# Division of the second modulation (scale2/shift2 applied to the transposed rows, into h2_T) between the scalar and vector engines

A Trainium2 kernel in raw Bass, reviewed for correctness before it was run.

## The reference

~~~python
import math
import jax, jax.numpy as jnp
from jax import lax
import numpy as np
D_MODEL = 2048
BATCH = 1
SEQ = 256
DEPTH = 1
CHUNK = 64
EPS = 1e-6
ATTN_WIDTH = D_MODEL // 2
HEAD_DIM = 64
N_Q_HEADS = ATTN_WIDTH // HEAD_DIM
N_KV_HEADS = max(1, N_Q_HEADS // 8)
Q_PER_KV = N_Q_HEADS // N_KV_HEADS
WINDOW = 128
WINDOW_CHUNKS = max(1, WINDOW // CHUNK)
KEY_BLOCK = WINDOW_CHUNKS * CHUNK
RET_WIDTH = D_MODEL - ATTN_WIDTH
RET_HEAD_DIM = 256
N_RET_HEADS = RET_WIDTH // RET_HEAD_DIM
D_FF = 4 * D_MODEL
KV_WIDTH = N_KV_HEADS * HEAD_DIM
IN_COLS = ATTN_WIDTH + 2 * KV_WIDTH + 4 * RET_WIDTH
N_MOD = 6
kernel_name = "hybrid_swa_sink_retention_block"
def _alibi_slopes(n_heads):
    return np.array([2.0 ** (-8.0 * (h + 1) / n_heads) for h in range(n_heads)], dtype=np.float32)
def _retention_log_gammas(n_heads):
    return np.log(1.0 - 2.0 ** (-5.0 - np.arange(n_heads, dtype=np.float64))).astype(np.float32)
def rmsnorm(x, g):
    xf = x.astype(jnp.float32)
    y = xf * lax.rsqrt(jnp.mean(xf * xf, axis=-1, keepdims=True) + EPS)
    return (y * g.astype(jnp.float32)).astype(x.dtype)
def modulate(h, shift, scale):
    return h * (1.0 + scale[:, None, :]) + shift[:, None, :]
def _band(t, n_chunks):
    parts = []
    for w in range(WINDOW_CHUNKS - 1, -1, -1):
        shifted = jnp.pad(t, ((0, 0), (w, 0), (0, 0), (0, 0), (0, 0)))[:, :n_chunks]
        parts.append(shifted)
    return jnp.concatenate(parts, axis=2)
def sliding_window_attention(q, k, v, sinks):
    b, t = q.shape[0], q.shape[1]
    n_chunks = t // CHUNK
    qc = q.reshape(b, n_chunks, CHUNK, N_KV_HEADS, Q_PER_KV, HEAD_DIM)
    kb = _band(k.reshape(b, n_chunks, CHUNK, N_KV_HEADS, HEAD_DIM), n_chunks)
    vb = _band(v.reshape(b, n_chunks, CHUNK, N_KV_HEADS, HEAD_DIM), n_chunks)
    scores = jnp.einsum('bcqhgd,bckhd->bchgqk', qc, kb).astype(jnp.float32) * (HEAD_DIM ** -0.5)
    q_pos = (WINDOW_CHUNKS - 1) * CHUNK + np.arange(CHUNK)
    k_pos = np.arange(KEY_BLOCK)
    dist = jnp.asarray(np.abs(q_pos[:, None] - k_pos[None, :]).astype(np.float32))
    slopes = jnp.asarray(_alibi_slopes(N_Q_HEADS)).reshape(N_KV_HEADS, Q_PER_KV)
    scores = scores - slopes[:, :, None, None] * dist
    key_chunk = jnp.arange(n_chunks)[:, None] - (WINDOW_CHUNKS - 1) + jnp.asarray(k_pos // CHUNK)[None, :]
    valid = (key_chunk >= 0)[None, :, None, None, None, :]
    scores = jnp.where(valid, scores, jnp.float32(-1e30))
    s = sinks.astype(jnp.float32).reshape(N_KV_HEADS, Q_PER_KV)[None, None, :, :, None, None]
    m = jnp.maximum(jnp.max(scores, axis=-1, keepdims=True), s)
    p = jnp.exp(scores - m)
    probs = p / (jnp.sum(p, axis=-1, keepdims=True) + jnp.exp(s - m))
    out = jnp.einsum('bchgqk,bckhd->bcqhgd', probs.astype(v.dtype), vb)
    return out.reshape(b, t, N_Q_HEADS * HEAD_DIM)
def retention(q, k, v):
    b, t = q.shape[0], q.shape[1]
    n_chunks = t // CHUNK
    f32 = jnp.float32
    def to_chunks(a):
        return a.astype(f32).reshape(b, n_chunks, CHUNK, N_RET_HEADS, RET_HEAD_DIM).transpose(1, 0, 3, 2, 4)
    qc, kc, vc = to_chunks(q), to_chunks(k) * (RET_HEAD_DIM ** -0.5), to_chunks(v)
    log_g = jnp.asarray(_retention_log_gammas(N_RET_HEADS))
    idx = jnp.arange(CHUNK, dtype=f32)
    intra_decay = jnp.exp(log_g[:, None, None] * jnp.abs(idx[:, None] - idx[None, :]))
    cross_decay = jnp.exp(log_g[:, None] * (idx + 1.0))
    state_decay = jnp.exp(log_g[:, None] * (CHUNK - 1.0 - idx))
    chunk_decay = jnp.exp(log_g * CHUNK)
    def step(state, xs):
        qi, ki, vi = xs
        a = jnp.einsum('bhqd,bhkd->bhqk', qi, ki) * intra_decay[None]
        o = jnp.einsum('bhqk,bhkv->bhqv', a, vi)
        o = o + jnp.einsum('bhqd,bhdv->bhqv', qi, state) * cross_decay[None, :, :, None]
        state = state * chunk_decay[None, :, None, None] + jnp.einsum(
            'bhkd,bhkv->bhdv', ki * state_decay[None, :, :, None], vi)
        return state, o
    s0 = jnp.zeros((b, N_RET_HEADS, RET_HEAD_DIM, RET_HEAD_DIM), f32)
    _, outs = lax.scan(step, s0, (qc, kc, vc))
    return outs.transpose(1, 0, 3, 2, 4).reshape(b, t, N_RET_HEADS, RET_HEAD_DIM)
def head_group_norm(y, g):
    mu = jnp.mean(y, axis=-1, keepdims=True)
    var = jnp.mean(jnp.square(y - mu), axis=-1, keepdims=True)
    yn = (y - mu) * lax.rsqrt(var + EPS)
    return yn.reshape(y.shape[0], y.shape[1], -1) * g.astype(jnp.float32)
def setup_inputs(seed: int = 0) -> dict:
    key = jax.random.key(seed)
    ks = jax.random.split(key, 16)
    f32 = jnp.float32
    nrm = lambda k, shape, s: jax.random.normal(k, shape, f32) * s
    return {
        "x": nrm(ks[0], (BATCH, SEQ, D_MODEL), 1.0),
        "c": nrm(ks[1], (BATCH, D_MODEL), 1.0),
        "w_ada": nrm(ks[2], (DEPTH, D_MODEL, N_MOD * D_MODEL), 0.5 * D_MODEL ** -0.5),
        "b_ada": nrm(ks[3], (DEPTH, N_MOD * D_MODEL), 0.01),
        "g_mix": 1.0 + nrm(ks[4], (DEPTH, D_MODEL), 0.02),
        "w_in": nrm(ks[5], (DEPTH, D_MODEL, IN_COLS), D_MODEL ** -0.5),
        "beta_attn": 1.0 + nrm(ks[6], (DEPTH, ATTN_WIDTH), 0.02),
        "sinks": nrm(ks[7], (DEPTH, N_Q_HEADS), 1.0),
        "g_ret": 1.0 + nrm(ks[8], (DEPTH, RET_WIDTH), 0.02),
        "w_out": nrm(ks[9], (DEPTH, D_MODEL, D_MODEL), D_MODEL ** -0.5),
        "g_ffn": 1.0 + nrm(ks[10], (DEPTH, D_MODEL), 0.02),
        "w1": nrm(ks[11], (DEPTH, D_MODEL, D_FF), D_MODEL ** -0.5),
        "w2": nrm(ks[12], (DEPTH, D_FF, D_MODEL), D_FF ** -0.5),
        "g_final": 1.0 + nrm(ks[13], (D_MODEL,), 0.02),
    }
def reference(x, c, w_ada, b_ada, g_mix, w_in, beta_attn, sinks, g_ret, w_out, g_ffn, w1, w2, g_final):
    b, t, _ = x.shape
    for layer in range(DEPTH):
        mod = c @ w_ada[layer] + b_ada[layer]
        sh1, sc1, gt1, sh2, sc2, gt2 = jnp.split(mod, N_MOD, axis=-1)
        h = modulate(rmsnorm(x, g_mix[layer]), sh1, sc1)
        proj = h @ w_in[layer]
        cuts = np.cumsum([ATTN_WIDTH, KV_WIDTH, KV_WIDTH, RET_WIDTH, RET_WIDTH, RET_WIDTH])
        qa, ka, va, qr, kr, vr, gr = jnp.split(proj, cuts, axis=-1)
        ya = sliding_window_attention(
            qa.reshape(b, t, N_Q_HEADS, HEAD_DIM),
            ka.reshape(b, t, N_KV_HEADS, HEAD_DIM),
            va.reshape(b, t, N_KV_HEADS, HEAD_DIM),
            sinks[layer]) * beta_attn[layer]
        yr = retention(qr.reshape(b, t, N_RET_HEADS, RET_HEAD_DIM),
                       kr.reshape(b, t, N_RET_HEADS, RET_HEAD_DIM),
                       vr.reshape(b, t, N_RET_HEADS, RET_HEAD_DIM))
        yr = (jax.nn.silu(gr.astype(jnp.float32)) * head_group_norm(yr, g_ret[layer])).astype(x.dtype)
        y = jnp.concatenate([ya.astype(x.dtype), yr], axis=-1) @ w_out[layer]
        x = x + gt1[:, None, :] * y
        h2 = modulate(rmsnorm(x, g_ffn[layer]), sh2, sc2)
        f = jnp.square(jax.nn.relu(h2 @ w1[layer])) @ w2[layer]
        x = x + gt2[:, None, :] * f
    return rmsnorm(x, g_final)
_drawn_inputs = setup_inputs
def setup_inputs(seed=0):
    import zlib
    import numpy as np
    out = dict(_drawn_inputs(seed))
    spreads = {}
    factors = {'b_ada': 2.878,
     'g_mix': 5.408,
     'beta_attn': 25.723,
     'sinks': 8.0,
     'g_ret': 38.336,
     'g_ffn': 18.901,
     'g_final': 7.88}
    for name, (base, spread) in spreads.items():
        noise = np.random.default_rng([zlib.crc32(name.encode()), seed]).standard_normal(out[name].shape)
        drawn = base * np.exp(spread * noise) if base else spread * noise
        out[name] = __import__('jax').numpy.asarray(drawn.astype(out[name].dtype))
    for name, factor in factors.items():
        out[name] = (out[name] * factor).astype(out[name].dtype)
    return out
~~~

## The kernel before

This version failed with a data race:

~~~text
RaceCondition: Single-core race (core 0)
READ(small_79) without proper synchronization with prior op WRITE(small_79) which is DVE instruction #352, but this READ is only synchronized with DVE instructions through #350.
Prior Instruction I-6432 : DVE TensorScalarPtr out=[dt.float32@small_79_set+96:[[348, 128], [1, 16]]] in=[dt.float32@ps_set+1536:[[2048, 128], [1, 16]], 1, dt.float32@small_79_set+16:[[348, 128], [1, 16]]] op0=AluOpType.add reverse0=False op1=AluOpType.mult reverse1=False apply_transpose=False is_tensor_scalar_addr=False is_scalar_tensor_tensor=True is_tensor_tensor_scan=False negate_second_output=False  update:S[mod_ready]++1
Current Instruction I-6436 : DVE TensorScalarPtr wait:S[turned]>=9 out=[dt.float32@h2_T_58_set+256:[[4096, 128], [1, 256]]] in=[dt.float32@ps_set+256:[[2048, 128], [1, 256]], dt.float32@small_79_set+97:[[348, 128], [1, 1]], dt.float32@small_79_set+113:[[348, 128], [1, 1]]] op0=AluOpType.mult reverse0=False op1=AluOpType.add reverse1=False apply_transpose=False is_tensor_scalar_addr=False is_scalar_tensor_tensor=False is_tensor_tensor_scan=False negate_second_output=False  update:S[h_ready]++1
~~~

Parts that the change does not touch are left out, as marked.

~~~python
from contextlib import ExitStack
import numpy as np
import concourse.bass as bass
from concourse import mybir
F32 = mybir.dt.float32
F32R = mybir.dt.float32r
ACT = mybir.ActivationFunctionType
ALU = mybir.AluOpType
AX_X = mybir.AxisListType.X
P = 128
D = 2048
T = 256
TT = T // P
KT = D // P
CHUNK = 64
HEAD = 64
KV_COLS = 128
ATTN = D // 2
RET_HEAD = 256
RET_HEADS = (D - ATTN) // RET_HEAD
PAIRS = ATTN // P
FF = 4 * D
EPS = 1e-6
G = 2048
STAGES = 4
SLOTS = 6
FEAT_COLS = 256
TOK_COLS = 512
STRIPS = D // TOK_COLS
# ... lines 30 to 35 left out
HALF = KT // 2
# ... lines 37 to 42 left out
JOBS = w_in_jobs(0, []) + w_in_jobs(HALF, [("tok", VR0 + TOK_COLS, 0, KT)])
JOBS += [("out_attn", TOK_COLS * n, 0, HALF) for n in range(STRIPS)]
JOBS += [("out_ret", TOK_COLS * n, HALF, HALF) for n in range(STRIPS)]
J_B = len(w_in_jobs(0, []))
J_BQ, J_BGR = J_B + 1, J_B + 8
J_OA = J_BGR + 3
J_V = next(j for j, job in enumerate(JOBS) if job[1:] == (VR0 + TOK_COLS, 0, KT))
J_OR = J_OA + STRIPS
J_MLP = J_OR + STRIPS
OPEN = 4
N_GROUPS = [2] + [nk // (8 if kind == "feat" else 4) for kind, _, _, nk in JOBS[1:]]
GROUPS = [(j, q) for q in range(2) for j in range(OPEN)] + [(j, q) for j in range(OPEN, len(JOBS)) for q in range(N_GROUPS[j])]
FIRST = [GROUPS.index((j, 0)) for j in range(len(JOBS))]
LAST_GROUP = [GROUPS.index((j, N_GROUPS[j] - 1)) for j in range(len(JOBS))]
G_B, G_OA = FIRST[J_B], FIRST[J_OA]
SUPER = FF // D
G_MLP = len(GROUPS)
F_JOBS = D // FEAT_COLS
T_GROUPS = 4
SH1, SC1, GT1, SH2, SC2, GT2 = (n * D for n in range(6))
MOD_UNITS = [(GT1, 1), (SC2, 0), (GT2, 1)]
ACC_OF = (None, 0, 1, 1, 0)
PRE = 5 * KT
BIASES = (None, 32, 32, 48, 48)
CHUNKS = [(0, 2), (2, 2), (4, 2), (6, 2), (8, 2), (10, 2), (12, 4)]
SEGMENTS = [(0, 4), (4, 4), (8, 8)]
CHUNKS_BEFORE = [0, 2, 4, 7]
# ... lines 70 to 74 left out
ITEMS = [("tile", n) for n in range(KT)]
# ... lines 76 to 81 left out
ITEM_OF_GROUP = [i for i, item in enumerate(ITEMS) if item[0] == "group"]
ITEM_OF_TILE = [i for i, item in enumerate(ITEMS) if item[0] == "tile"]
ITEM_OF_ROW = [i for i, item in enumerate(ITEMS) if item[0] == "row"]
READY = [max(0, i + 1 - KT) for i in range(len(ITEMS))]
FILLS = [sum(i % SLOTS == slot for i in range(len(ITEMS))) for slot in range(SLOTS)]
V_MIX, V_FFN, V_BETA, V_GRET, V_C = 0, 16, 32, 40, 48
def key_count(t):
    return P * (t + 1)
def build(nc, x, c, w_ada, b_ada, g_mix, w_in, beta_attn, sinks, g_ret, w_out, g_ffn, w1, w2,
          g_final, consts, decay_in, out):
    with ExitStack() as ctx:
# ... lines 93 to 100 left out
        def sem(name):
            return ctx.enter_context(nc.semaphore(name))
# ... lines 103 to 111 left out
        rows = sb("rows", [P, TOK_COLS], F32, y_at + 8192)
        h2_T = sb("h2_T", [P, KT, T], F32, y_at)
        hid_hl = sb("hid_hl", [P, KT, 2 * T], F32R, y_at)
        stage_at = region(48)
# ... lines 116 to 139 left out
        vec_T = small[:, 0:64]
        scale1, shift1, scale2, shift2 = (small[:, 64 + 16 * n:80 + 16 * n] for n in range(4))
        sink4 = small[:, 128:160]
        nsink4 = small[:, 160:192]
# ... lines 144 to 162 left out
        ps_job = ctx.enter_context(nc.psum_tensor("ps_job", [P, 4, 512], F32))
        ps = ctx.enter_context(nc.psum_tensor("ps", [P, 4, 512], F32))
# ... lines 165 to 176 left out
        vec_turned, vec_ready, mod_summed, mod_ready = map(sem, ("vec_turned", "vec_ready", "mod_summed", "mod_ready"))
        squares, normed, turned, turned_out = map(sem, ("squares", "normed", "turned", "turned_out"))
        h_ready, mod_hi, act_ready = map(sem, ("h_ready", "mod_hi", "act_ready"))
        kv_spread, kv_ready, scaled_keys = map(sem, ("kv_spread", "kv_ready", "scaled_keys"))
        scores_done, logits_ready, exp_done, probs_ready = map(sem, ("scores_done", "logits_ready", "exp_done", "probs_ready"))
# ... lines 182 to 367 left out
        def _(act):
# ... lines 369 to 384 left out
            def copy_normed(rounds):
                for r in rounds:
                    act.wait_ge(turned, r + 1)
                    nc.scalar.activation(xn_T[:, 2 * r:2 * r + 2, :], ps[:, r % 4, :].rearrange("p (k n) -> p k n", k=2),
                                         ACT.Copy).then_inc(turned_out, 1)
# ... lines 390 to 401 left out
            def modulate(k0, n):
                for k in range(k0, k0 + n):
                    nc.scalar.activation(xn_T[:, k, :], xn_T[:, k, :], ACT.Identity,
                                         bias=shift1[:, k:k + 1], scale=scale1[:, k:k + 1]).then_inc(h_ready, 1)
            def modulated_head(k0, n):
                act.wait_ge(h_ready, k0 + n)
                nc.scalar.activation(act_hl[:, k0:k0 + n, 0:T], xn_T[:, k0:k0 + n, :], ACT.Copy).then_inc(mod_hi, 1)
            static_group(0)
# ... lines 410 to 456 left out
                    for e in range(2):
                        s = slice(at + e * nk, at + (e + 1) * nk)
                        i = 2 * t + e
                        nc.scalar.activation(probs[b % 2][:, s], probs[b % 2][:, s], ACT.Exp, bias=nmax[:, i:i + 1], accum_out=p_sum[:, i:i + 1]).then_inc(exp_done, 1)
                nc.scalar.activation(p_sink, d_sink, ACT.Exp).then_inc(exp_done, 1)
            def normalise(b):
                act.wait_ge(inv_ready, b + 1)
                for t in range(TT):
                    nk, at = key_count(t), 256 * t
                    for e in range(2):
                        s = slice(at + e * nk, at + (e + 1) * nk)
                        last = nc.scalar.activation(probs[b % 2][:, s], probs[b % 2][:, s], ACT.Copy, scale=p_inv[:, 2 * t + e:2 * t + e + 1])
                last.then_inc(probs_ready, 1)
            def copy_probs_T(b):
                act.wait_ge(probs_turned, b + 1)
                if b:
                    act.wait_ge(pv_done, b)
                nc.scalar.activation(probs_T[:, 256:768], ps[:, 2, :], ACT.Copy).then_inc(probs_T_ready, 1)
                nc.scalar.activation(probs_T[:, 0:256], ps[:, 3, 0:256], ACT.Copy).then_inc(probs_T_ready, 1)
            def attention_head(b):
                act.wait_ge(pv_done, b + 1)
                if b == 0:
                    act.wait_ge(group_used, G_B)
                nc.scalar.activation(act_hl[:, b, 0:T], ps[:, 3, 256:512], ACT.Copy, scale=vec_T[:, V_BETA + b:V_BETA + b + 1]).then_inc(att_hi, 1)
            def retention_head(h):
                act.wait_ge(ret_turned, h + 1)
                if h == 0:
                    act.wait_ge(group_used, G_OA)
                for e in range(2):
                    k = 2 * h + e
                    nc.scalar.activation(act_hl[:, PAIRS + k, 0:T], ps[:, h, e * T:(e + 1) * T], ACT.Copy,
                                         scale=vec_T[:, V_GRET + k:V_GRET + k + 1]).then_inc(ret_hi, 1)
            for g, (j, q) in enumerate(GROUPS):
                if g >= 2:
                    static_group(g)
                if pair_at(g, 5) is not None:
                    normalise(pair_at(g, 5))
                if g - 2 in LAST_GROUP[:J_B]:
                    keep_half(LAST_GROUP.index(g - 2))
                if g - 2 in LAST_GROUP[J_OA:J_OR]:
                    keep_attn_part(LAST_GROUP.index(g - 2))
                if g - 2 == LAST_GROUP[J_V]:
                    act.wait_ge(evacuated, J_V)
                    act.wait_ge(group_used, LAST_GROUP[J_V] + 1)
                    nc.scalar.activation(result_of(J_V), psum_of(J_V), ACT.Copy).then_inc(evacuated, 1)
                if g == OPEN:
                    modulate_segment(1)
                if g == G_B:
                    modulate_segment(2)
                if g == G_B + 3:
                    act.wait_ge(kv_spread, 2)
                    nc.scalar.activation(k_dup[:, :, :], ps[:, 0, :].rearrange("p (k n) -> p k n", k=2), ACT.Copy,
                                         scale=float(HEAD) ** -0.5).then_inc(scaled_keys, 1)
                if pair_at(g, 8) is not None:
                    attention_head(pair_at(g, 8))
                if pair_at(g, 4) is not None:
                    exps(pair_at(g, 4))
                if pair_at(g, 7) is not None:
                    copy_probs_T(pair_at(g, 7))
                if g in (LAST_GROUP[J_BGR] + 3, LAST_GROUP[J_BGR + 1] + 3):
                    n = (g - LAST_GROUP[J_BGR] - 3) // 2
                    act.wait_ge(evacuated, J_BGR + n + 1)
                    cols = slice(n * TOK_COLS, (n + 1) * TOK_COLS)
                    nc.scalar.activation(gate[:, :, cols], gate[:, :, cols], ACT.Silu).then_inc(gate_silu, 1)
                if g == G_OA + 4:
                    root(gn_std, gn_var, 2)
                if g in (G_OA + 6, G_OA + 7):
                    retention_head(2 * (g - G_OA - 6))
                    retention_head(2 * (g - G_OA - 6) + 1)
                if j > J_OR and q == 1:
                    row_squares(j - 1 - J_OR, v_ret[:, 0, 0, :])
                if j >= J_OR and q == 1:
                    copy_gate(j - J_OR, j - J_OR + 1)
            static_group(G_MLP)
            row_squares(STRIPS - 1, v_ret[:, 0, 0, :], 3)
            static_group(G_MLP + 1)
            act.wait_ge(mod_ready, 5)
            for k in range(KT):
                if k % 2 == 0:
                    act.wait_ge(turned, 8 + k // 2 + 1)
                if k == 1:
                    continue
                nc.scalar.activation(h2_T[:, k, :], ps[:, (k // 2) % 4, (k % 2) * T:(k % 2 + 1) * T], ACT.Identity,
                                     bias=shift2[:, k:k + 1], scale=scale2[:, k:k + 1]).then_inc(h_ready, 1)
            def fills(g0, u):
                return FILLS[u % STAGES] + (g0 - G_MLP + u) // STAGES + 1
            def hidden_cross(n, used, pair):
                if isinstance(n, int) and n == 0:
                    act.wait_ge(x_updated, TT * STRIPS)
                else:
                    act.wait_ge(hid_ready, n)
                copy_cross(used, pair)
            def hidden_head(n, k0):
                act.wait_ge(hid_f32, n + 1)
                nc.scalar.activation(hid_hl[:, bass.ds(k0, 2), 0:T], tmp[:, :, :], ACT.Copy).then_inc(hid_hi, 1)
            PB = J_MLP % 2
            def w1_first(n0, g0, fill0, after_w2):
                for u in range(4):
                    if u >= 2 or after_w2:
                        round_group(g0 + u, u % STAGES, u % 2, fill0(u))
                    if u == 2:
                        hidden_cross(n0, g0 + 2, PB)
                    if u == 3:
                        hidden_head(n0, 0)
            def w1_two(n0, g0, fill0, m):
                for u in range(4):
                    jj, q = u // 2, u % 2
                    round_group(g0 + 4 + u + m * 4, u % STAGES, q, fill0(u) + 1 + m)
                    if q == 0:
                        hidden_cross(n0 + 1 + jj + m * 2, g0 + 4 + 2 * jj + m * 4, (PB + 1 + jj) % 2)
                    else:
                        hidden_head(n0 + 1 + jj + m * 2, m * 4 + 2 + 2 * jj)
            def w1_rest(n0, g0, fill0):
                with act.Fori(0, F_JOBS // 2 - 1) as m:
                    w1_two(n0, g0, fill0, m)
            w1_first(0, G_MLP, lambda u: fills(G_MLP, u), False)
            w1_rest(0, G_MLP, lambda u: fills(G_MLP, u))
            def w2_block(g0, fill0, n_last, last):
                for jj in range(STRIPS - 1 if last else STRIPS):
                    for q in range(T_GROUPS):
                        u = 4 * jj + q
                        round_group(g0 + u, u % STAGES, u % 2, fill0(q) + jj)
                        if jj == 0 and q == 0:
                            hidden_cross(n_last, g0, (PB + 1) % 2)
                        if jj == 0 and q == 1:
                            hidden_head(n_last, KT - 2)
                        if last and jj > 0 and q == 1:
                            row_squares(jj - 1, gate_rows[:, 0, 0:512])
                        if last and q == 2:
                            if jj == 0:
                                act.wait_ge(hid_ready, n_last + 1)
                            copy_gate(jj, STRIPS + jj + 1)
            def last_strip(g0, fill0):
                for q in range(T_GROUPS):
                    act.wait_ge(stage_full[q % STAGES], 16 * (fill0(q) + STRIPS - 1))
                    act.wait_ge(group_used, strip_free(g0, q))
                    nc.scalar.activation(strip_weights(q)[0], stage[:, q % STAGES, :], ACT.Copy).then_inc(hi_ready, 1)
                row_squares(STRIPS - 2, gate_rows[:, 0, 0:512])
                copy_gate(STRIPS - 1, 2 * STRIPS)
            with act.Fori(0, SUPER - 1) as s:
                g0 = G_MLP + 16 + s * 32
                w2_block(g0, lambda q: fills(G_MLP + 16, q) + s * 8, 7 + s * 8, False)
                g1 = G_MLP + 32 + s * 32
                fill1 = lambda u: fills(G_MLP + 32, u) + s * 8
                n1 = 8 + s * 8
                w1_first(n1, g1, fill1, True)
                w1_rest(n1, g1, fill1)
            gl = G_MLP + 16 + 32 * (SUPER - 1)
            w2_block(gl, lambda q: fills(gl, q), 8 * SUPER - 1, True)
            last_strip(gl, lambda q: fills(gl, q))
            row_squares(STRIPS - 1, gate_rows[:, 0, 0:512], 4)
            act.wait_ge(normed, 3)
            act.wait_ge(gained, STRIPS - 1)
            nc.scalar.activation(f_acc[:, 1, 0:D // 2], f_acc[:, 1, 0:D // 2], ACT.Copy, scale=rstd[:, 1:2]).then_inc(act_out, 1)
            act.wait_ge(act_out, 1)
            act.dma_start(out_v[:, 1, 0:D // 2], f_acc[:, 1, 0:D // 2]).then_inc(out_stored, 16)
        @block.tensor
        def _(pe):
            pe.wait_ge(vec_loaded, 80)
            pe.wait_ge(cst_loaded, 16)
            nc.tensor.transpose(ps[:, 0, 0:64], vec_rows[:, :], ident[0:64, 0:64]).then_inc(vec_turned, 1)
            def turn_normed(rounds):
                for r in rounds:
# ... lines 620 to 623 left out
                    for e in range(2):
                        for t in range(TT):
                            k = 2 * r + e
                            last = nc.tensor.matmul(ps[:, r % 4, e * T + t * P:e * T + (t + 1) * P], x_sb[:, t, k * P:(k + 1) * P],
                                                    diag[:, t, :], start=True, stop=True)
                    last.then_inc(turned, 1)
            def sum_early(k):
                item = ITEM_OF_TILE[k]
# ... lines 632 to 651 left out
            def turn_second(r):
                pe.wait_ge(x_normed, r // 2 + 1)
                if r >= 4:
                    pe.wait_ge(h_ready, KT + 2 * (r - 4) + 2)
                for e in range(2):
                    for t in range(TT):
                        k = 2 * r + e
                        last = nc.tensor.transpose(ps[:, r % 4, e * T + t * P:e * T + (t + 1) * P], xn2[:, t, k * P:(k + 1) * P], ident)
                last.then_inc(turned, 1)
            def sum_mod(a, bank, col):
                for k in range(KT):
# ... lines 663 to 873 left out
            PB = J_MLP % 2
# ... lines 875 to 948 left out
        def _(dve):
# ... lines 950 to 957 left out
            def sum_tile(n):
# ... lines 959 to 964 left out
                nc.vector.scalar_tensor_tensor(out=acc[:, a, 0:cols], in0=stage[:, item % SLOTS, 0:cols], scalar=vec_T[:, V_C + k:V_C + k + 1],
                                               in1=acc[:, a, 0:cols], op0=ALU.mult, op1=ALU.add).then_inc(lo_ready, 1)
            def add_rows(b):
                dve.wait_ge(rows_summed, b + 1)
                if b == 0:
                    dve.wait_ge(rows_loaded, 64)
                nc.vector.tensor_tensor(rows[:, :], rows[:, :], ps[:, 2, :], ALU.add).then_inc(lo_ready, 2)
            def row_norm(total, roots):
                nc.vector.tensor_scalar(mean_sq, total, 1.0 / D, EPS, ALU.mult, ALU.add).then_inc(var_ready, 1)
                dve.wait_ge(std_ready, roots)
                link(nc.vector.reciprocal(rstd, std))
                return refine(rstd, mean_sq, newton[:, 0:2])
            def refine(r, v, step):
                link(nc.vector.tensor_tensor(step, r, r, ALU.mult))
                link(nc.vector.scalar_tensor_tensor(out=step, in0=step, scalar=-0.5, in1=v, op0=ALU.mult, op1=ALU.mult))
                return nc.vector.scalar_tensor_tensor(out=r, in0=step, scalar=1.5, in1=r, op0=ALU.add, op1=ALU.mult)
            def make_diag():
                for t in range(TT):
# ... lines 983 to 986 left out
            def add_early(k):
# ... lines 988 to 993 left out
                dve.wait_ge(tile_added, k // 2)
                nc.vector.scalar_tensor_tensor(out=total, in0=tile, scalar=c_k, in1=total, op0=ALU.mult, op1=ALU.add).then_inc(tile_added, 1)
            dve.wait_ge(acc_zeroed, 1)
            for k in range(1, 9, 2):
# ... lines 998 to 1009 left out
            def take_modulation(s):
# ... lines 1011 to 1013 left out
                nc.vector.scalar_tensor_tensor(out=scale1[:, k:k + nk], in0=sums[:, nk:2 * nk], scalar=1.0, in1=vec_T[:, V_MIX + k:V_MIX + k + nk],
                                               op0=ALU.add, op1=ALU.mult).then_inc(mod_ready, 1)
                dve.wait_ge(mod_ready, s + 1)
            def copy_quarters(s, sums, cols):
# ... lines 1018 to 1025 left out
            dve.wait_ge(early_loaded, 64)
            nc.vector.tensor_tensor(early_sums[:, 0:2 * P], early_sums[:, 0:2 * P], ps_job[:, 3, 0:2 * P], ALU.add).then_inc(early_added, 1)
            def modulate_first(s):
                k0, n = CHUNKS[CHUNKS_BEFORE[s]]
                for k in range(k0, k0 + n):
                    nc.vector.tensor_scalar(xn_T[:, k, :], xn_T[:, k, :], scale1[:, k:k + 1], shift1[:, k:k + 1],
                                            ALU.mult, ALU.add).then_inc(h_ready, 1)
            def modulated_tails(s):
                for chunk in range(CHUNKS_BEFORE[s], CHUNKS_BEFORE[s + 1]):
# ... lines 1035 to 1043 left out
            def sum_cross(dst, pair, crossed):
                dve.wait_ge(cross_copied, crossed)
                nc.vector.tensor_tensor(dst, ps_job[:, 2 * pair:2 * pair + 2, 0:T], tmp[:, :, :], ALU.add).then_inc(evacuated, 1)
            def logits(b):
                dve.wait_ge(scores_done, b + 1)
                for t in range(TT):
                    nk, at = key_count(t), 256 * t
                    for e in range(2):
                        h = 2 * b + e
                        slope = 2.0 ** (-8.0 * (h + 1) / (2 * PAIRS))
                        last = nc.vector.scalar_tensor_tensor(out=probs[b % 2][:, at + e * nk:at + (e + 1) * nk], in0=dist[:, P * t:P * t + nk],
                                                              scalar=float(np.float32(slope)), in1=ps[:, e, P * t:P * t + nk],
                                                              op0=ALU.mult, op1=ALU.add)
                        if (t, e) != (TT - 1, 1):
                            steps[0] += 1
# ... lines 1059 to 1067 left out
                link(nc.vector.scalar_tensor_tensor(out=nmax, in0=mx, scalar=-1.0, in1=nsink4[:, 4 * b:4 * b + 4], op0=ALU.mult, op1=ALU.min))
                nc.vector.tensor_tensor(d_sink, sink4[:, 4 * b:4 * b + 4], nmax, ALU.add).then_inc(logits_ready, 1)
            def invert_sums(b):
                dve.wait_ge(exp_done, 5 * b + 5)
                link(nc.vector.tensor_tensor(p_den, p_sum, p_sink, ALU.add))
                nc.vector.reciprocal(p_inv, p_den).then_inc(inv_ready, 1)
            def attention_tail(b):
# ... lines 1075 to 1077 left out
            def group_stats():
# ... lines 1079 to 1088 left out
                dve.wait_ge(vec_step, steps[0])
                nc.vector.tensor_scalar(gn_var, bn2.rearrange("p (i m) -> p i m", m=2)[:, :, 1], EPS, None, ALU.add).then_inc(var_ready, 1)
            def group_norm(h):
                if h == 0:
# ... lines 1093 to 1118 left out
            def gated_strip(part, n, spread):
# ... lines 1120 to 1127 left out
                link(last)
                link(nc.vector.tensor_tensor(x_sb[:, :, s], x_sb[:, :, s], part[:, :, s], ALU.add))
            def add_residual(part, n, j, pair, used, rows=None):
                s = slice(n * 512, (n + 1) * 512)
# ... lines 1132 to 1138 left out
                if rows is not None:
                    dve.wait_ge(vec_step, steps[0])
                    nc.vector.tensor_tensor(x_sb[:, 0, s], x_sb[:, 0, s], part[:, 0, s], ALU.add).then_inc(x_updated, 1)
                    dve.wait_ge(group_used, used)
                nc.vector.tensor_tensor(part[:, 1, s], ps_job[:, 2 * pair + 1, :], gate_n, ALU.mult).then_inc(evacuated, 1)
                if rows is None:
                    dve.wait_ge(vec_step, steps[0])
                    nc.vector.tensor_tensor(x_sb[:, 0, s], x_sb[:, 0, s], part[:, 0, s], ALU.add).then_inc(x_updated, 1)
                dve.wait_ge(evacuated, j + 1)
                nc.vector.tensor_tensor(x_sb[:, 1, s], x_sb[:, 1, s], part[:, 1, s], ALU.add).then_inc(x_updated, 1)
            def add_projected(n, j, pair):
                s = slice(n * 512, (n + 1) * 512)
                gate_n = tmp.rearrange("p a n -> p (a n)")
                dve.wait_ge(group_used, LAST_GROUP[j] + 1)
                if n == 0:
                    dve.wait_ge(evacuated, J_OR)
                nc.vector.tensor_tensor(y_part[:, :, s], y_part[:, :, s], ps_job[:, 2 * pair:2 * pair + 2, :], ALU.add).then_inc(evacuated, 1)
                dve.wait_ge(evacuated, j + 1)
                dve.wait_ge(gate_copied, n + 1)
# ... lines 1158 to 1162 left out
                link(last)
                nc.vector.tensor_tensor(x_sb[:, :, s], x_sb[:, :, s], y_part[:, :, s], ALU.add).then_inc(x_updated, TT)
            def take_out(j):
                kind, c0, k0, nk = JOBS[j]
# ... lines 1167 to 1171 left out
                    add_projected(j - J_OR, j, pair)
                    return
                dve.wait_ge(group_used, LAST_GROUP[j] + 1)
                if j in (J_B, J_V + 1):
                    dve.wait_ge(evacuated, j)
                dst = tmp[:, :, :] if j == J_B else result_of(j)
                nc.vector.tensor_tensor(dst, psum_of(j), result_of(j), ALU.add).then_inc(evacuated, 1)
            for g, (j, q) in enumerate(GROUPS):
                for i in range(ITEM_OF_GROUP[g - 1] + 1 if g else 0, ITEM_OF_GROUP[g]):
                    if g and ITEMS[i][0] == "tile":
                        sum_tile(ITEMS[i][1])
                    elif g and ITEMS[i][1] % 2:
                        add_rows(ITEMS[i][1] // 2)
                if g == OPEN:
                    copy_quarters(1, ps_job[:, 3, :], 2 * P)
                    take_modulation(1)
                    dve.wait_ge(turned_out, 8)
                    modulate_first(1)
                if g:
                    split_group(g, ITEM_OF_GROUP[g] % SLOTS, (g - G_MLP) % 2, g + 1, group_width(g))
                if g == OPEN:
                    modulated_tails(1)
                if pair_at(g, 8) is not None:
                    attention_tail(pair_at(g, 8))
                if g - 2 in LAST_GROUP[J_B:J_OA] and g - 2 != LAST_GROUP[J_V]:
                    take_out(LAST_GROUP.index(g - 2))
                if g - 1 in LAST_GROUP[J_OR:]:
                    take_out(LAST_GROUP.index(g - 1))
                if g == G_B - 1:
                    copy_quarters(2, ps[:, 3, :], 4 * P)
                    take_modulation(2)
                    modulate_first(2)
                if g == G_B:
                    modulated_tails(2)
                if pair_at(g, 4) is not None:
                    invert_sums(pair_at(g, 4))
                if g == G_B + 3:
                    dve.wait_ge(kv_spread, 2)
                    nc.vector.tensor_copy(v_att[:, :, :], ps[:, 1, 0:256].rearrange("p (t n) -> p t n", t=2)).then_inc(kv_ready, 1)
                if pair_at(g, 3) is not None:
                    logits(pair_at(g, 3))
                if g == G_OA + 2:
                    dve.wait_ge(decay_loaded, 16)
                    for h in range(RET_HEADS):
                        dve.wait_ge(qk_done, h + 1)
                        nc.vector.tensor_tensor(decay[:, h, :], ps[:, h, 0:384], decay[:, h, :], ALU.mult).then_inc(qk_decayed, 1)
                if g == G_OA + 3:
                    group_stats()
                if g in (G_OA + 4, G_OA + 5):
                    group_norm(2 * (g - G_OA - 4))
                    group_norm(2 * (g - G_OA - 4) + 1)
                if g in (G_OA + 6, G_OA + 7):
                    retention_tail(2 * (g - G_OA - 6))
                    retention_tail(2 * (g - G_OA - 6) + 1)
                if j == J_MLP - 1 and q == 1:
                    gated_strip(y_part, STRIPS - 1, STRIPS)
            def mean_so_far(squared):
                dve.wait_ge(squares, squared)
                link(nc.vector.tensor_reduce(bn2[:, 0:2], sq_sum.rearrange("p (t n) -> p t n", t=TT)[:, :, 0:STRIPS - 1], AX_X, ALU.add))
                nc.vector.tensor_scalar(part_mean, bn2[:, 0:2], 1.0 / D, EPS, ALU.mult, ALU.add).then_inc(var_ready, 1)
            split_group(G_MLP, 0, 0, G_MLP + 1)
            mean_so_far(2 * STRIPS)
            take_out(J_MLP - 1)
            def last_mean(ts):
                return nc.vector.scalar_tensor_tensor(out=mean_sq[:, ts], in0=last_squares[:, ts], scalar=1.0 / D, in1=part_mean[:, ts], op0=ALU.mult, op1=ALU.add)
            dve.wait_ge(squares, 2 + 2 * STRIPS)
            link(last_mean(slice(0, TT)))
            dve.wait_ge(std_ready, 2 + TT)
            link(nc.vector.reciprocal(rstd, std))
            link(refine(rstd, mean_sq, newton[:, 0:2]))
            def normalise_quarter(q):
                s = slice(q * 512, (q + 1) * 512)
                for t in range(TT):
                    last = nc.vector.tensor_scalar(xn2[:, t, s], x_sb[:, t, s], rstd[:, t:t + 1], None, ALU.mult)
                    if t == 0:
                        steps[0] += 1
                        last.then_inc(vec_step, 1)
                last.then_inc(x_normed, 1)
            def split_hidden(r):
                ks = slice(2 * r, 2 * r + 2)
                if r == 0:
                    dve.wait_ge(turned, 9)
                    nc.vector.tensor_scalar(h2_T[:, 1, :], ps[:, 0, T:2 * T], scale2[:, 1:2], shift2[:, 1:2], ALU.mult, ALU.add).then_inc(h_ready, 1)
                dve.wait_ge(h_ready, KT + 2 * r + 2)
                nc.vector.tensor_copy(act_hl[:, ks, 0:T], h2_T[:, ks, :]).then_inc(mod_hi, 1)
                dve.wait_ge(mod_hi, len(CHUNKS) + r + 1)
                nc.vector.tensor_tensor(act_hl[:, ks, T:2 * T], h2_T[:, ks, :], act_hl[:, ks, 0:T].bitcast(F32),
                                        ALU.subtract).then_inc(act_ready, 1)
            normalise_quarter(0)
            dve.wait_ge(mod_summed, 5)
            nc.vector.tensor_copy(shift2, ps[:, 2, 0:KT]).then_inc(mod_ready, 1)
            nc.vector.scalar_tensor_tensor(out=scale2, in0=ps[:, 3, 0:KT], scalar=1.0, in1=vec_T[:, V_FFN:V_FFN + KT],
                                           op0=ALU.add, op1=ALU.mult).then_inc(mod_ready, 1)
            normalise_quarter(1)
            for r in range(8):
                split_hidden(r)
                if r < 2:
                    normalise_quarter(2 + r)
                if r == 3:
                    split_group(G_MLP + 1, 1, 1, G_MLP + 2)
            PB = J_MLP % 2
            def hidden(n, crossed, j_done, pair):
                sum_cross(tmp[:, :, :], pair, crossed)
                dve.wait_ge(evacuated, j_done)
                nc.vector.scalar_tensor_tensor(out=tmp[:, :, :], in0=tmp[:, :, :], scalar=0.0, in1=tmp[:, :, :],
                                               op0=ALU.max, op1=ALU.mult).then_inc(hid_f32, 1)
            def hidden_tail(n, k0):
                dve.wait_ge(hid_hi, n + 1)
                nc.vector.tensor_tensor(hid_hl[:, bass.ds(k0, 2), T:2 * T], tmp[:, :, :], hid_hl[:, bass.ds(k0, 2), 0:T].bitcast(F32),
                                        ALU.subtract).then_inc(hid_ready, 1)
            def add_strip(jj, used, pair):
                s = slice(jj * 512, (jj + 1) * 512)
                dve.wait_ge(group_used, used)
                dve.wait_ge(f_zeroed, 1)
                nc.vector.tensor_tensor(f_acc[:, :, s], f_acc[:, :, s], ps_job[:, 2 * pair:2 * pair + 2, :], ALU.add).then_inc(evacuated, 1)
            def sum_gate_rows(slot, k, fill, summed):
                dve.wait_ge(gate_rows_full[slot], 16 * fill)
                if isinstance(summed, int) and summed == 0:
                    dve.wait_ge(bias_loaded[1], 64)
                else:
                    dve.wait_ge(gate_rows_used, summed)
                nc.vector.scalar_tensor_tensor(out=acc[:, 1, :], in0=gate_rows[:, slot, :], scalar=vec_T[:, bass.ds(V_C + k, 1)],
                                               in1=acc[:, 1, :], op0=ALU.mult, op1=ALU.add).then_inc(gate_rows_used, 1)
            def w1_two(n0, g0, j0, m, first=False):
                for jj in range(2):
                    for q in range(2):
                        u = 2 * jj + q
                        g = g0 + 4 + u + m * 4
                        split_group(g, u % STAGES, u % 2, g + 1)
                        n = n0 + 1 + jj + m * 2
                        if q == 0:
                            hidden(n, 1 + n, j0 + 2 + jj + m * 2, (PB + 1 + jj) % 2)
                        else:
                            hidden_tail(n, m * 4 + 2 + 2 * jj)
                            if first:
                                sum_gate_rows(jj, 2 + jj, 2, 2 + jj)
            def w1_rest(n0, g0, j0, m0=0):
                with dve.Fori(m0, F_JOBS // 2 - 1) as m:
                    w1_two(n0, g0, j0, m)
            def w1_first(n0, g0, j0, after_w2):
                for u in range(4):
                    if u >= 2 or after_w2:
                        split_group(g0 + u, u % STAGES, u % 2, g0 + u + 1)
                    if u == 0 and after_w2:
                        add_strip(STRIPS - 1, g0, (PB + 1) % 2)
                    if u == 2:
                        hidden(n0, 1 + n0, j0 + 1, PB)
                    if u == 3:
                        hidden_tail(n0, 0)
                    if u >= 2 and not after_w2:
                        sum_gate_rows(u - 2, u - 2, 1, u - 2)
            def apply_gain(n):
                cols = slice(n * 512, (n + 1) * 512)
                dve.wait_ge(gfin_loaded, 16)
                dve.wait_ge(x_updated, TT * (STRIPS + n + 1))
                for t in range(TT):
                    last = nc.vector.tensor_tensor(f_acc[:, t, cols], x_sb[:, t, cols], acc[:, 0, cols], ALU.mult)
                    if t == 0:
                        steps[0] += 1
                        last.then_inc(vec_step, 1)
                last.then_inc(gained, 1)
            def w2_block(g0, j0, n_last, last, s=None):
                for jj in range(STRIPS - 1 if last else STRIPS):
# ... lines 1335 to 1375 left out
            def finish_rows(t):
# ... lines 1377 to 1380 left out
                link(nc.vector.tensor_tensor(f_acc[:, t, fourth], ps_job[:, 2 * ((PB + STRIPS - 1) % 2) + t, :], gate_n, ALU.mult))
                nc.vector.tensor_tensor(x_sb[:, t, fourth], x_sb[:, t, fourth], f_acc[:, t, fourth], ALU.add).then_inc(x_updated, 1)
                dve.wait_ge(squares, 2 + 4 * STRIPS - TT + t + 1)
                ts = slice(t, t + 1)
# ... lines 1385 to 1400 left out
_INS = ["x", "c", "w_ada", "b_ada", "g_mix", "w_in", "beta_attn", "sinks", "g_ret", "w_out", "g_ffn", "w1", "w2", "g_final"]
# ... lines 1402 to 1419 left out
def kernel(**inputs):
# ... lines 1421 to 1425 left out
    args = [nc.dram_tensor(n, a.shape, mybir.dt.from_np(a.dtype), kind="ExternalInput").ap() for n, a in arrays.items()]
    out = nc.dram_tensor("out_y", (1, T, D), F32, kind="ExternalOutput").ap()
# ... lines 1428 to 1431 left out
~~~

## The change

The normalised rows before the MLP are transposed by the tensor engine into the four `ps` banks, modulated with `scale2` and `shift2` into `h2_T`, and split into high and low parts in `act_hl`. Earlier, the vector engine produced feature tile 1 itself while the scalar engine produced the other fifteen. The change gives all sixteen tiles to the scalar engine, which already waits for the finished modulation vectors, and leaves the vector engine with only the split.

~~~diff
--- before.py
+++ after.py
@@ -533,10 +533,8 @@
             act.wait_ge(mod_ready, 5)
             for k in range(KT):
                 if k % 2 == 0:
                     act.wait_ge(turned, 8 + k // 2 + 1)
-                if k == 1:
-                    continue
                 nc.scalar.activation(h2_T[:, k, :], ps[:, (k // 2) % 4, (k % 2) * T:(k % 2 + 1) * T], ACT.Identity,
                                      bias=shift2[:, k:k + 1], scale=scale2[:, k:k + 1]).then_inc(h_ready, 1)
             def fills(g0, u):
                 return FILLS[u % STAGES] + (g0 - G_MLP + u) // STAGES + 1
@@ -1248,11 +1246,8 @@
                         last.then_inc(vec_step, 1)
                 last.then_inc(x_normed, 1)
             def split_hidden(r):
                 ks = slice(2 * r, 2 * r + 2)
-                if r == 0:
-                    dve.wait_ge(turned, 9)
-                    nc.vector.tensor_scalar(h2_T[:, 1, :], ps[:, 0, T:2 * T], scale2[:, 1:2], shift2[:, 1:2], ALU.mult, ALU.add).then_inc(h_ready, 1)
                 dve.wait_ge(h_ready, KT + 2 * r + 2)
                 nc.vector.tensor_copy(act_hl[:, ks, 0:T], h2_T[:, ks, :]).then_inc(mod_hi, 1)
                 dve.wait_ge(mod_hi, len(CHUNKS) + r + 1)
                 nc.vector.tensor_tensor(act_hl[:, ks, T:2 * T], h2_T[:, ks, :], act_hl[:, ks, 0:T].bitcast(F32),
~~~

## The check

The check is the build for the chip, then a run in the instruction-level simulator with its race detector on. The run must end, and the outputs must be finite and agree with the reference within bounds. The ways it can end:

A. it passes
B. a data race: two accesses to the same memory (SBUF, PSUM or DRAM) that nothing orders, a PSUM bank conflict among them
C. a semaphore race: a wait that different increments can meet, or an increment or clear that is not ordered with a wait and can change what the wait sees
D. deadlock or hang: instructions wait on each other for ever, whether the build finds the cycle, the simulator stops, or the run times out
E. NaN or inf turns up in an output or on the way
F. wrong values: finite, but they differ from the reference by more than the check allows
G. a read of memory that was never written or still holds another tile's data, or an access out of bounds
H. the build refuses the kernel: no space, an operand or instruction that the hardware rules do not allow, or a check of the builder such as low-precision accumulation
I. the chip stops the program with an error

## The review, before the run

**The reported race.** The vector engine read `scale2[:, 1:2]` after only `dve.wait_ge(turned, 9)`. That wait leads back to the first `x_normed`, which precedes the write of `scale2`. The reading instruction is gone. In the code shown, the only remaining readers of `scale2` and `shift2` are the scalar activations, behind `act.wait_ge(mod_ready, 5)`. `take_modulation(0..2)` gives 3, the `shift2` copy gives 4 and the `scale2` instruction gives 5. All five come from the vector engine in order, so the wait covers both vectors.

**`turned`.** The first pass leaves it at 8. For k = 0 the scalar engine waits for 9, and that increment sits on the last of the four transposes of round 0. The wait therefore also covers the half `T:2T` that k = 1 now reads. Later even k wait for 10 to 16, one per round.

**`h_ready`.** The first modulation leaves 16. The loop now adds 16 from one engine in order, where it used to be 15 plus 1 from two engines. `split_hidden(r)` waits for `KT + 2 * r + 2`: 18 means tiles 0 and 1 are written, and 32 means all are. The total is unchanged and the order is stricter. The scalar engine has itself waited for 16 in `modulated_head`, so the two phases do not mix.

**PSUM `ps`.** `turn_second(4)` rewrites bank 0 after `h_ready` 18, so both halves have been read by then; rounds 5 to 7 follow with 20, 22 and 24. The modulation sums in banks 2 and 3 are read before `normalise_quarter(1)`. Rounds 2 and 3 wait for `x_normed` 2, so those reads are ordered before the transposes. Removing the vector read also ends two engines reading bank 0 unordered, which the Trainium skill's PSUM page lists as a collision.

**Deadlock.** `x_normed` 1 allows rounds 0 and 1, and `mod_ready` 5 follows without needing `h_ready`. Scalar tiles 0 and 1 raise `h_ready` to 18, which releases `split_hidden(0)`. Then `normalise_quarter(2)` gives `x_normed` 3 for round 4. `split_hidden(1)` needs 20 from round 1, already transposed, and the last quarter follows. No cycle.

**`h2_T` over older data.** It shares `y_at` with `rows` and `hid_hl`. The scalar writes follow `mod_ready` 5, which comes after the vector engine's last `y_part` work and after `mod_summed` 5. `hid_hl` is first written after `hid_f32`, which the vector engine raises after all eight `split_hidden` calls.

**`act_hl` split.** The copy raises `mod_hi` to `len(CHUNKS) + r + 1`, and the subtraction waits for exactly that. The seven earlier increments are scalar heads, which the vector tails presumably waited for in the omitted lines.

**Shapes, operands and numerics.** Tile 1 uses the same `[128, 256]` activation with `[128, 1]` scale and bias as its fifteen neighbours. The affine result is the same apart from rounding. All of `h2_T` is written before `split_hidden` reads it.

**Least trusted place.** The failed run stopped near the start of this section. The rest of the MLP, the looped `w1`/`w2` groups and the final row norm gained no evidence from it, and parts of them are omitted. The change does not alter any semaphore total those parts use.

A 90%, B 4%, C 1%, D 1%, E 0.5%, F 2%, G 0.5%, H 0.5%, I 0.5%.

Forecast: A.

## The result

The version passed the check. It also gave the right result on a Trainium2 chip.

## Why

**The race that the earlier run named.** The report gives a write at `small_79_set+96`, sixteen columns wide. By `small[:, 64 + 16 * n:80 + 16 * n]` that is `scale2`. The unordered reads, at `+97` and `+113`, are `scale2[:, 1:2]` and `shift2[:, 1:2]` in the vector engine's own `tensor_scalar` for tile 1.

That instruction waited only for `turned` to reach 9. Round 0 of `turn_second` needs `x_normed` 1, which `normalise_quarter(0)` raises. In the vector engine's code both modulation vectors are written after that quarter, so the chain through the tensor engine could not cover them. The report agrees: the write is #352, and the read is synchronised only through #350.

**Why the new reader is ordered.** Tile 1 now runs on the scalar engine behind `act.wait_ge(mod_ready, 5)`. `take_modulation(s)` counts to `s + 1`, which makes 3 after its last call. The `shift2` copy makes 4 and the `scale2` instruction makes 5. A wait for 4 would have covered `shift2` alone and left the reported write open to the new reader (not run).

**The transposed data.** For k = 0 the scalar engine waits for `turned` 9, whose increment is on the last of round 0's four transposes. Tile 1 is the upper half of the same bank, so it needs no further wait.

**The count on `h_ready`.** It stands at 16 after the first modulation. The loop now raises it to 32 from one engine in order, so 18 can only mean that tiles 0 and 1 are written.

In the earlier version the scalar engine skipped tile 1. Its tiles 0 and 2 could therefore bring the count to 18 while the vector engine's tile 1 was still in flight. `split_hidden(0)` waits for 18 and reads tile 1. A bare `mod_ready` wait added on the vector engine would have ordered the small vectors but left this count ambiguous (not run).

**Both edits belong together.** With the vector instruction removed and the `continue` kept, the count would stop at 16 + 15 = 31, and `split_hidden(7)` waits for 16 + 14 + 2 = 32. Before that, `split_hidden(0)` could read a tile 1 that was never written in this phase (not run).

**Reuse of `ps`.** Round 4 rewrites bank 0. The tensor engine's order comes from `pe.wait_ge(h_ready, KT + 2 * (r - 4) + 2)`, which is 18, after both halves have been read. It also needs `x_normed` 3. Rounds 5 to 7 wait for 20, 22 and 24.

**No cycle.** In the vector engine's code, `mod_ready` 5 stands before `split_hidden(0)`. The scalar engine can then finish tiles 0 and 1 from a round for which `turn_second` waits only for `x_normed` 1. That gives 18, releases `split_hidden(0)`, and lets `normalise_quarter(2)` follow.

**What is not settled.** The report names one race and stops. It does not show whether the ambiguous count, or the two engines reading bank 0 without order, would have been reported next. The later MLP is partly left out above, so for it the passing run is the evidence.

## On a chip

The race report does not say whether the missing same-engine wait would have returned stale data at the chip's real timing. The Trainium skill's page "VectorE: DVE Perf Modes" records a per-partition scalar read stale by the very next vector instruction, and no longer stale with one vector instruction between. In the earlier version the two instructions of `normalise_quarter(1)` stood between the write of `scale2` and the read. Here the chip run also gave the right result, but one right run does not by itself prove every ordering.

## The review in hindsight

The forecast was right. The deciding step was tying the report to `dve.wait_ge(turned, 9)`, which "leads back to the first `x_normed`, which precedes the write of `scale2`", and then counting `mod_ready` as 3, 4, 5 for the new reader. The `h_ready` totals and the release order through `x_normed` 3 were also worked out with numbers.

One point was left thin. The review says of `h_ready` that "the total is unchanged and the order is stricter", but not what the looser order allowed. In the earlier code the scalar engine's tiles 0 and 2 could make 18 without tile 1, as the `continue` at `k == 1` shows. That makes moving the work, and not merely adding a `mod_ready` wait on the vector engine, the sounder repair. It does not affect the forecast.

## What to carry to other kernels

A wait that comes back through another engine covers, of the first engine's own work, only what that engine had finished when it raised the semaphore that started the chain. Check whether the operand was written after that point, even when reader and writer are one engine: the Trainium skill's VectorE page says the drain between vector instructions does not make such a read safe. When two engines raise one counting semaphore, check whether one of them alone can reach the awaited number. When work moves between engines, recount the total against every wait.
